# A change to a kernel

A Trainium2 kernel in raw Bass. Each change is traced through the code before it is run; then its result is given, and at the end why.

## The inputs

From the reference program:

~~~python
D_MODEL = 1024
BATCH = 1
SEQ = 512
DEPTH = 1
HEAD_DIM = 64
N_HEADS_NSA = 8
N_KV_NSA = 2
GROUP_NSA = N_HEADS_NSA // N_KV_NSA
N_HEADS_DIL = 8
ROPE_THETA = 500000.0
ROPE_DIM = HEAD_DIM // 4
CMP_BLOCK = 32
CMP_STRIDE = 16
CMP_HIDDEN = 256
SLC_BLOCK = 64
SLC_TOPK = 16
WIN_NSA = 512
DIL_CONFIGS = ((128, 1), (512, 4), (2048, 16))
BAND_BLOCK = 128
SLC_CHUNK = 64
N_EXPERTS = 32
TOP_K = 4
D_FF = D_MODEL
SWIGLU_LIMIT = 7.0
SWIGLU_ALPHA = 1.702
RMS_EPS = 1e-6
NEG_INF = -1e30
FORCE_SCORE = 1e9
Q_NSA = N_HEADS_NSA * HEAD_DIM
KV_NSA = N_KV_NSA * HEAD_DIM
Q_DIL = N_HEADS_DIL * HEAD_DIM
MIX_WIDTH = Q_NSA + Q_DIL
IN_WIDTHS = (Q_NSA, KV_NSA, KV_NSA, KV_NSA, KV_NSA, KV_NSA, KV_NSA, 3 * N_HEADS_NSA, Q_DIL, Q_DIL, Q_DIL)
IN_WIDTH = sum(IN_WIDTHS)
IN_SPLITS = tuple(int(s) for s in np.cumsum(IN_WIDTHS)[:-1])
SCALE = HEAD_DIM ** -0.5
kernel_name = "hybrid_nsa_dilated_moe_layer"
_drawn_inputs = setup_inputs
def setup_inputs(seed: int = 0) -> dict:
    key = jax.random.key(seed)
    ks = jax.random.split(key, 26)
    f32 = jnp.float32
    L = DEPTH
    def nrm(k, shape, scale):
        return jax.random.normal(k, shape, f32) * scale
    def gain(k, shape):
        return 1.0 + 0.05 * jax.random.normal(k, shape, f32)
    start = jax.random.randint(ks[2], (BATCH, 1), 0, 2048, jnp.int32)
    return {
        "x": nrm(ks[0], (BATCH, SEQ, D_MODEL), 1.0),
        "c": nrm(ks[1], (BATCH, D_MODEL), 1.0),
        "positions": start + jnp.arange(SEQ, dtype=jnp.int32)[None, :],
        "w_ada": nrm(ks[3], (L, D_MODEL, 6 * D_MODEL), D_MODEL ** -0.5),
        "b_ada": nrm(ks[4], (L, 6 * D_MODEL), 0.02),
        "g_pre_mix": gain(ks[5], (L, D_MODEL)),
        "g_post_mix": gain(ks[6], (L, D_MODEL)),
        "g_pre_ffn": gain(ks[7], (L, D_MODEL)),
        "g_post_ffn": gain(ks[8], (L, D_MODEL)),
        "w_in": nrm(ks[9], (L, D_MODEL, IN_WIDTH), D_MODEL ** -0.5),
        "cmp_pos": nrm(ks[10], (L, CMP_BLOCK, HEAD_DIM), 0.1),
        "w_cmp_k1": nrm(ks[11], (L, CMP_BLOCK * HEAD_DIM, CMP_HIDDEN), (CMP_BLOCK * HEAD_DIM) ** -0.5),
        "w_cmp_k2": nrm(ks[12], (L, CMP_HIDDEN, HEAD_DIM), CMP_HIDDEN ** -0.5),
        "w_cmp_v1": nrm(ks[13], (L, CMP_BLOCK * HEAD_DIM, CMP_HIDDEN), (CMP_BLOCK * HEAD_DIM) ** -0.5),
        "w_cmp_v2": nrm(ks[14], (L, CMP_HIDDEN, HEAD_DIM), CMP_HIDDEN ** -0.5),
        "g_out_nsa": gain(ks[15], (L, Q_NSA)),
        "g_out_dil": gain(ks[16], (L, Q_DIL)),
        "w_o": nrm(ks[17], (L, MIX_WIDTH, D_MODEL), MIX_WIDTH ** -0.5),
        "w_router": nrm(ks[18], (L, D_MODEL, N_EXPERTS), D_MODEL ** -0.5),
        "b_router": nrm(ks[19], (L, N_EXPERTS), 0.01),
        "w_up": nrm(ks[20], (L, N_EXPERTS, D_MODEL, 2 * D_FF), D_MODEL ** -0.5),
        "b_up": nrm(ks[21], (L, N_EXPERTS, 2 * D_FF), 0.02),
        "w_down": nrm(ks[22], (L, N_EXPERTS, D_FF, D_MODEL), D_FF ** -0.5),
        "b_down": nrm(ks[23], (L, N_EXPERTS, D_MODEL), 0.02),
    }
def setup_inputs(seed=0):
    import zlib
    import numpy as np
    out = dict(_drawn_inputs(seed))
    spreads = {}
    factors = {'b_up': 6.024, 'b_down': 8.0}
    for name, (base, spread) in spreads.items():
        noise = np.random.default_rng([zlib.crc32(name.encode()), seed]).standard_normal(out[name].shape)
        drawn = base * np.exp(spread * noise) if base else spread * noise
        out[name] = __import__('jax').numpy.asarray(drawn.astype(out[name].dtype))
    for name, factor in factors.items():
        out[name] = (out[name] * factor).astype(out[name].dtype)
    return out
~~~

## The kernel

This version passes the check below. Parts that the changes do not touch are left out, as marked.

~~~python
from contextlib import ExitStack
import numpy as np
import concourse.bass as bass
from concourse import mybir
ALU = mybir.AluOpType
ACT = mybir.ActivationFunctionType
AX = mybir.AxisListType
F32 = mybir.dt.float32
BF16 = mybir.dt.bfloat16
I32 = mybir.dt.int32
U32 = mybir.dt.uint32
P = 128
SEQ = 512
D = 1024
NT = SEQ // P
KT = D // P
HD = 64
# ... lines 18 to 22 left out
SLOTS = 64
LIMIT = 7.0
ALPHA = 1.702
N_SLC, N_WIN, N_DIL = 0, 1, 2
MAGIC = 12582912.0
PAD_ROW = 1024
C_ID, C_IOTA, C_TRI, C_MB, C_MULT, C_CM, C_CV, C_US = 0, 128, 256, 384, 896, 1408, 1536, 1664
C_INVF, C_SEL4, C_RT, C_HALF, C_PADH, C_NEGP, C_I32 = 1792, 1800, 1801, 1849, 1850, 1851, 1852
C_ALL = 1884
def shape_constants():
# ... lines 33 to 40 left out
        mult = (dist >= 0) * ((dist <= 128).astype(int) + (dist % 4 == 0) + (dist % 16 == 0))
# ... lines 42 to 55 left out
    half = p // SLOTS
# ... lines 57 to 61 left out
def hybrid_layer(nc, a, out):
# ... lines 63 to 74 left out
    with ExitStack() as ctx:
        W_ALL = 53200
        arena = ctx.enter_context(nc.sbuf_tensor("arena", [P, W_ALL], F32))
        ps = ctx.enter_context(nc.psum_tensor("ps", [P, 8, 512], F32))
        def sem(name):
            return ctx.enter_context(nc.semaphore(name))
        def take(at, *shape, parts=P, dt=F32):
            n = int(np.prod(shape))
            v = arena[0:parts, at:at + (n if dt in (F32, I32, U32) else n // 2)]
            if dt != F32:
                v = v.bitcast(dt)
            if len(shape) > 1:
                names = "abcd"[:len(shape)]
                v = v.rearrange(f"p ({' '.join(names)}) -> p {' '.join(names)}",
                                **{k: s for k, s in zip(names[1:], shape[1:])})
            return v
        def bc(ap, axis, n):
            v = ap.unsqueeze(axis)
            shape = list(v.shape)
            shape[axis] = n
            return v.broadcast_to(shape)
        A_AT, B_AT, D_AT, P_AT = [0, 16384], [8192, 24576], 32768, 40960
        upw = [[take(at[par], KT, 2, 512) for at in (A_AT, B_AT)] for par in range(2)]
        dnw = take(D_AT, 2, 2, 2, D)
        stage = [take(0, NT, 512), take(2048, NT, 512)]
        xn = take(0, NT, D)
        kdup = take(4096, NT, 6, 2, HD)
# ... lines 102 to 108 stand in the diff
        xs = take(36864, NT, D)
# ... lines 110 to 115 stand in the diff
        bias_b = take(26624, 3, 3 * D, parts=32, dt=BF16)
        cur = [P_AT]
        def put(*shape, parts=P, dt=F32):
            n = int(np.prod(shape))
            v = take(cur[0], *shape, parts=parts, dt=dt)
            cur[0] += n if dt in (F32, I32, U32) else (n + 1) // 2
            return v
        cf = put(C_ALL)
        ident = cf[:, C_ID:C_ID + P]
        identb, trib, usb, onesb = [put(P, dt=BF16) for _ in range(4)]
        mb_b = put(512, dt=BF16)
# ... lines 127 to 145 left out
        gate_all, row_all = put(68), put(68)
        xg_in = cf[:, C_MB:C_MB + 512]
        gate_c, idxs_c = put(1), put(1, dt=I32)
        assert cur[0] <= W_ALL, cur[0]
        cur[0] = small_end
# ... lines 151 to 158 stand in the diff
        cvec, ctmp = put(KT), put(3, KT)
# ... lines 160 to 170 stand in the diff
        mrow = pbuf[:, 2:4, :]
        rope_t = ptb[:, 0:2, :].rearrange("p a (b c) -> p (a b) c", c=256)
        silu_c = ptb[:, 2, 0:KT * 32].rearrange("p (j n) -> p j n", n=32)
        zero = pbuf[:, 3, :]
        diag = pbuf[:, 0, :].rearrange("p (a b) -> p a b", b=P)
# ... lines 176 to 179 left out
        maskb = take(17152, NT, 32, dt=BF16)
        cnt, nch = take(17216, 32), take(17248, 32)
        scan = [take(17280, 48), take(17344, 48)]
        flat_e = take(17408, NT, 32)
        prod = take(17664, 16, 32)
# ... lines 185 to 191 stand in the diff
        at_ring = {item: n for n, item in enumerate(RING)}
        IN_COLS = [(0, 512), (512, 1024), (1024, 1304), (1304, 1816), (1816, 2328), (2328, 2840)]
        def ring_view(n):
            kind, m = RING[n]
            v = ring[n % 2]
            if kind == "c1":
# ... lines 198 to 210 stand in the diff
        vt_ps, vt_sb, row_sb, modc_ps, modc_sb = [sem(n) for n in ("vt_ps", "vt_sb", "row_sb", "modc_ps", "modc_sb")]
        chain, achain, pchain = sem("dve_chain"), sem("act_chain"), sem("pool_chain")
        silu_e, silu_ready, trig_in, trig_ready = [sem(n) for n in ("silu_e", "silu_ready", "trig_in", "trig_ready")]
        sumsq, ms_ready, root_ready = [sem(n) for n in ("sumsq", "ms_ready", "root_ready")]
        xn_ready, tile_tr, ev_dve, ev_act = [sem(n) for n in ("xn_ready", "tile_tr", "ev_dve", "ev_act")]
        pj_ps, pj_ev, roped, tg_ps, tg_ev, ab_ready = [
            sem(n) for n in ("pj_ps", "pj_ev", "roped", "tg_ps", "tg_ev", "ab_ready")]
# ... lines 218 to 228 stand in the diff
        gx_in, gx_out = sem("gx_in"), sem("gx_out")
        a_in, b_in = [sem("a_in0"), sem("a_in1")], [sem("b_in0"), sem("b_in1")]
        d_in = [sem("d_in0"), sem("d_in1")]
        biasw_in = [sem("biasw_in0"), sem("biasw_in1")]
        sel_ready, sel_ps, idx_ready, gathered, moved, xg_tr, xgT_ready = [
            sem(n) for n in ("sel_ready", "sel_ps", "idx_ready", "gathered", "moved", "xg_tr", "xgT_ready")]
        up_a, up_b, glu_ready, sig_ready, act_ready, act_tr, actT_ready, dn_a, dn_b, y_ready, scattered, turn = [
            sem(n) for n in ("up_a", "up_b", "glu_ready", "sig_ready", "act_ready", "act_tr", "actT_ready", "dn_a", "dn_b",
                             "y_ready", "scattered", "pool_turn")]
        fin_in, fin_ready, out_done, tail_chain = [sem(n) for n in ("fin_in", "fin_ready", "out_done", "tail_chain")]
        PJ = {n: NT * n for n in range(6)}
        GROUPS = [("qraw", j) for j in range(4)] + [("qrot", j) for j in range(4)] + \
                 [("dup", j) for j in range(6)] + [("kwin", j) for j in range(2)] + \
# ... lines 242 to 249 stand in the diff
            sp.dma_start(cf[:, :], consts[:, :]).then_inc(consts_in, 16)
            sp.dma_start(cvec[:, :], c_d.rearrange("a (p j) -> (a p) j", j=KT)).then_inc(c_in, 16)
            vecs = [("b_ada", 48), ("g_pre_mix", 8), ("g_post_mix", 8), ("g_pre_ffn", 8), ("g_post_ffn", 8),
                    ("g_out_nsa", 4), ("g_out_dil", 4)]
            row = 0
            for name, n in vecs:
                sp.dma_start(vr[row:row + n, :], a[name].rearrange("l (r q) -> (l r) q", q=P)).then_inc(vec_in, 16)
                row += n
            sp.dma_start(cposr, a["cmp_pos"][0].rearrange("(m s) d -> m (s d)", s=2)).then_inc(vec_in, 16)
            for i in range(NT):
                sp.dma_start(xs[:, i, :], x_d[i * P:(i + 1) * P, :]).then_inc(x_in, 16)
                if i == 0:
                    sp.dma_start(posi[:, :], pos_d.rearrange("a (i p) -> p (a i)", p=P),
                                 allow_slow_non_contiguous=True).then_inc(pos_in, 16)
                    sp.dma_start(brow[:, :], a["b_router"].broadcast_to([P, 32])).then_inc(brow_in, 16)
# ... lines 265 to 271 stand in the diff
                    slot_used(n - 2)
                if kind == "ada":
                    src = w_ada[:, :, m * 512:(m + 1) * 512]
                elif kind == "in":
                    src = w_in[:, :, IN_COLS[m][0]:IN_COLS[m][1]]
                elif kind == "c1":
                    src = w_c1[m]
                else:
                    src = w_o[:, :, m * 512:(m + 1) * 512]
                sp.dma_start(ring_view(n), src).then_inc(ring_in[n % 2], 16)
# ... lines 282 to 287 left out
            def load_up(y, par, e, dst):
                src = w_up[y][:, bass.ds(e, 1)] if not isinstance(e, int) else w_up[y][:, e:e + 1]
# ... lines 290 to 292 left out
            def load_dn(y, e):
                src = w_dn[y][:, bass.ds(e, 1)] if not isinstance(e, int) else w_dn[y][:, e:e + 1]
                for h in range(2):
                    sp.dma_start(dnw[:, y, h], src[:, :, h].rearrange("p e q n -> p (e q) n")).then_inc(d_in[y], 16)
# ... lines 297 to 303 stand in the diff
            load_up(1, 0, 0, upw[0][1])
            for i in range(NT):
                sp.wait_ge(x2_ready, i + 1)
                sp.dma_start(x2_d[i * P:(i + 1) * P, :], xs[:, i, :]).then_inc(x2_out, 16)
            for i in range(NT):
                sp.wait_ge(xn_ready, NT + i + 1)
                sp.dma_start(xn2_d[2 * i * P:2 * (i + 1) * P, :].rearrange("(p h) n -> p (h n)", h=2), xn2[:, i, :])\
                  .then_inc(xn2_out, 16)
            sp.wait_ge(x2_out, 16 * NT)
# ... lines 313 to 353 left out
        def _(pool):
# ... lines 355 to 359 left out
            for dst, at, n in ((identb, C_ID, P), (trib, C_TRI, P), (usb, C_US, P), (mb_b, C_MB, 512), (cm_b, C_CM, P)):
                pool.tensor_copy(dst, cf[:, at:at + n]).then_inc(bconst, 1)
# ... lines 362 to 365 left out
                if part < 2:
                    pool.tensor_tensor(bias_f[:, :], bias_f[:, :], bias_b[:, part, :], ALU.subtract)\
                        .then_inc(bias_split, 1)
                    pool.wait_ge(bias_split, 2 * part + 2)
# ... lines 370 to 382 stand in the diff
                .then_inc(scattered, 16)
            pool.wait_ge(scattered, 16)
            pool.wait_ge(xn2_out, 16 * NT)
            def gather():
# ... lines 387 to 411 left out
        def _(act_e):
            links = [0]
            def link(ins):
                links[0] += 1
                ins.then_inc(achain, 1)
                act_e.wait_ge(achain, links[0])
# ... lines 418 to 423 stand in the diff
                act_e.wait_ge(sumsq, before + 1)
            act_e.wait_ge(c_in, 16)
            act_e.activation(ctmp[:, 0, :], cvec, ACT.Exp, scale=-1.0).then_inc(silu_e, 1)
# ... lines 427 to 433 left out
            def tile_evac(base, dst, ab):
                for kt in range(1, KT, 2):
                    act_e.wait_ge(tile_tr, base + kt + 1)
                    act_e.activation(dst[:, kt, :], ps[:, kt % 4, :], ACT.Identity, bias=ab[1][:, kt:kt + 1] if ab[1]
                                     is not None else 0.0, scale=ab[0][:, kt:kt + 1]).then_inc(ev_act, 1)
            act_e.wait_ge(ab_ready, 1)
            tile_evac(TILE_H, hT, (ab1[:, 0:8], ab1[:, 8:16]))
            def proj_evac(n):
                for i in range(NT):
# ... lines 443 to 458 left out
                    elif n == 2:
# ... lines 460 to 464 left out
                        act_e.activation(sg[:, i, :], b[:, 256:280], ACT.Exp, scale=-1.0).then_inc(pj_ev, 1)
                    else:
                        act_e.activation(v_dil[:, i, :], b, ACT.Copy).then_inc(pj_ev, 1)
# ... lines 468 to 470 left out
            act_e.activation(gel_u, ps[:, 0, 0:256], ACT.Copy).then_inc(gel_in, 1)
            act_e.wait_ge(gel_in, 2)
            act_e.activation(gel_e, gel_t, ACT.Exp, scale=-2.0 * float(np.sqrt(2.0 / np.pi))).then_inc(gel_out, 1)
# ... lines 474 to 512 stand in the diff
                act_e.activation(xn2[:, i, :], xs[:, i, :], ACT.Square, accum_out=st[:, 0, i:i + 1]).then_inc(sumsq, 1)
            root(NORM_H)
            act_e.wait_ge(ab_ready, 2)
            tile_evac(TILE_2, hT, (ab2[:, 0:8], ab2[:, 8:16]))
            act_e.wait_ge(gx_in, 1)
            act_e.activation(gk, gk, ACT.Exp).then_inc(gx_out, 1)
            def spread(turns):
                act_e.wait_ge(xg_tr, turns)
                for kt in range(KT):
                    src = ps[:, 2, (kt % 4) * P + (kt // 4) * SLOTS:(kt % 4) * P + (kt // 4) * SLOTS + SLOTS]
                    ins = act_e.activation(xgT[:, kt, :], src, ACT.Identity, bias=ab2[:, 8 + kt:9 + kt],
                                           scale=ab2[:, kt:kt + 1])
# ... lines 525 to 542 left out
        def _(v):
            links = [0]
            def link(ins):
                links[0] += 1
                ins.then_inc(chain, 1)
                v.wait_ge(chain, links[0])
            def rstd(norm, n, width):
                ss, ms, rt_, r, t = [st[:, row, 0:n] for row in range(5)]
                v.wait_ge(sumsq, SQ_BEFORE[norm + 1])
                if norm == NORM_Y:
                    link(v.tensor_tensor(ss, ss, st[:, 0, n:2 * n], ALU.add))
                v.tensor_scalar(ms, ss, 1.0 / width, EPS, ALU.mult, ALU.add).then_inc(ms_ready, 1)
                v.wait_ge(root_ready, norm + 1)
                link(v.reciprocal(r, rt_))
                link(v.tensor_tensor(t, r, r, ALU.mult))
                link(v.tensor_tensor(t, t, ms, ALU.mult))
                link(v.tensor_scalar(t, t, -0.5, 1.5, ALU.mult, ALU.add))
                link(v.tensor_tensor(r, r, t, ALU.mult))
# ... lines 561 to 609 left out
            def tile_evac(base, dst, ab):
                for kt in range(0, KT, 2):
                    v.wait_ge(tile_tr, base + kt + 1)
                    v.tensor_scalar(dst[:, kt, :], ps[:, kt % 4, :], ab[0][:, kt:kt + 1],
                                    ab[1][:, kt:kt + 1] if ab[1] is not None else None, ALU.mult,
                                    ALU.add if ab[1] is not None else ALU.bypass).then_inc(ev_dve, 1)
# ... lines 616 to 628 left out
            def group_evac(g):
                kind, j = GROUPS[g]
                v.wait_ge(tg_ps, g + 1)
                b = ps[:, 4 + g % 4, :]
                if kind in ("qraw", "qrot", "qdil"):
                    dst = {"qraw": qraw, "qrot": qrot, "qdil": qdil}[kind][:, j, :]
# ... lines 635 to 640 left out
                else:
                    dst = kslc[:, j - 4, :] if kind == "dup" else kwin[:, j, :] if kind == "kwin" else kdil[:, j, :]
# ... lines 643 to 669 left out
            for q in range(4):
                src = bass.AP(kc.tensor, kc.offset + q * SEQ, [[kc.ap[0][0], P], [2, 16], [16, 31]])
# ... lines 672 to 684 left out
            for g in range(2):
                src = bc(hps[:, :, 64 + 32 * g:96 + 32 * g], 2, 4)
# ... lines 687 to 696 left out
            v.tensor_tensor(p_view, s_view, bc(m32, 2, 32), ALU.add).then_inc(sc_in, 1)
            v.wait_ge(sc_exp, 1)
            link(v.tensor_reduce(l32, p_view, AX.X, ALU.add))
            link(v.reciprocal(l32, l32))
            sg4 = sg.rearrange("p i (h t) -> p i h t", t=3)
            link(v.tensor_tensor(sc8[:, 2], sc8[:, 1], sg4[:, :, :, 0], ALU.mult))
            link(v.tensor_tensor(p_view, p_view, bc(g32, 2, 32), ALU.mult))
            valid = cf[:, C_CV:C_CV + P].rearrange("p (i c) -> p i c", c=32)
            v.tensor_tensor(p_cmp.rearrange("p i (h c) -> p i h c", c=32), p_cmp.rearrange("p i (h c) -> p i h c", c=32),
# ... lines 706 to 714 stand in the diff
            v.wait_ge(modc_sb, 2)
            link(v.scalar_tensor_tensor(out=ab2[:, 0:8], in0=modc[:, 32:40], scalar=1.0, in1=vt[:, 64:72],
                                        op0=ALU.add, op1=ALU.mult))
# ... lines 718 to 778 stand in the diff
                    if n:
                        v.wait_ge(diag_ps, n)
                    for q in range(4):
                        kt = 4 * half + q
                        ins = v.tensor_scalar(diag[:, q, :], ident, modc[:, col + kt:col + kt + 1], None, ALU.mult)
                    ins.then_inc(diag_ready, 1)
                    v.wait_ge(diag_ps, n + 1)
# ... lines 786 to 798 stand in the diff
            for i in range(NT):
                v.tensor_scalar(xn2[:, i, :], xs[:, i, :], st[:, 3, i:i + 1], None, ALU.mult).then_inc(xn_ready, 1)
            tile_evac(TILE_2, hT, (ab2[:, 0:8], ab2[:, 8:16]))
            v.wait_ge(logit_ps, 1)
            link(v.tensor_tensor(lg, ps[:, 4, 0:P].rearrange("p (i e) -> p i e", e=32), bc(brow, 1, NT), ALU.add))
# ... lines 804 to 826 left out
            for s in range(5):
                src, dst = scan[s % 2], scan[(s + 1) % 2]
# ... lines 829 to 934 left out
        def _(pe):
# ... lines 936 to 940 left out
            def arrived(item):
                n = at_ring[item]
                pe.wait_ge(ring_in[n % 2], 16 * (n // 2 + 1))
                return ring_view(n)
# ... lines 945 to 964 left out
            def turn_tiles(base, src, ready, count):
                for kt in range(KT):
                    if kt >= 4:
                        pe.wait_ge((ev_dve, ev_act)[kt % 2], (base + kt - 4) // 2 + 1)
                    for i in range(NT):
                        if kt == 0:
                            pe.wait_ge(ready, count(i))
                        ins = pe.transpose(ps[:, kt % 4, i * P:(i + 1) * P], src[:, i, kt * P:(kt + 1) * P], ident)
                    ins.then_inc(tile_tr, 1)
# ... lines 974 to 987 left out
            def turn_group(g):
                kind, j = GROUPS[g]
                if g >= 4:
                    pe.wait_ge(tg_ev, g - 3)
                for i in range(NT):
                    if kind == "dup":
                        src = kdup[:, i, j].rearrange("p u d -> p (u d)")
                    else:
                        buf = stage[{"qraw": 0, "qrot": 0, "kwin": 1, "qdil": 0, "kdil": 1}[kind]]
                        src = buf[:, i, j * P:(j + 1) * P]
# ... lines 998 to 1053 left out
            for odd in range(2):
                for pair in range(4):
                    h = 2 * pair + odd
                    off = HD * odd
                    for i in range(NT):
                        at = (i % 2) * 256 + h * 32
                        ins = pe.matmul(ps[:, 4 + i // 2, at:at + 32], qraw[off:off + HD, pair, i * P:(i + 1) * P],
                                        kcT[off:off + HD, h // 4, :], start=False, stop=(odd == 1 and pair == 3),
                                        skip_group_check=True)
                if odd == 0:
                    ins.then_inc(row_turn, 1)
                    pe.wait_ge(row_turn, 1)
            ins.then_inc(sc_ps, 1)
            pe.wait_ge(pc_ready, 1)
            for g in range(2):
                for i in range(NT):
# ... lines 1070 to 1106 stand in the diff
                    pe.wait_ge(pt_dve, u + 1)
# ... lines 1108 to 1163 stand in the diff
                    ins = pe.matmul(ps[:, 4, 32 * i:32 * (i + 1)], hT[:, kt, i * P:(i + 1) * P], wr[:, kt, :],
                                    start=(kt == 0), stop=(kt == KT - 1))
            ins.then_inc(logit_ps, 1)
            pe.wait_ge(mask_ready, 1)
# ... lines 1168 to 1190 left out
            with pe.Fori(0, N_EXP // 2) as e2:
                for par in range(2):
# ... lines 1193 to 1195 left out
                    with pe.Fori(0, chunks) as j:
# ... lines 1197 to 1202 left out
                        for y in range(2):
                            pe.wait_ge((a_in, b_in)[y][par], weights_here * 2)
                            for h in range(2):
                                col = 1024 * h + 512 * y
# ... lines 1207 to 1251 left out
~~~

## The check

Each version is built for the chip and then run in the instruction-level simulator with its race detector on. The run must end, and the outputs must be finite and agree with the reference within bounds. A version can fail by a data race, a semaphore race, a deadlock, NaN or inf, wrong values, a read of memory that it has not written, or a refusal by the build. The simulator fills memory that was never written with NaN and refuses most reads of bytes that still belong to an earlier tile.

## Change 1, to the kernel above

~~~diff
--- before.py
+++ after.py
@@ -102,7 +102,7 @@
         ring = [take(8192, 4096), take(12288, 4096)]
         qraw, qrot, qdil, kdil = [take(16384 + 2048 * n, 4, SEQ) for n in range(4)]
         kslc, kwin = take(24576, 2, SEQ), take(25600, 2, SEQ)
-        o_all = take(26624, NT, D)
+        yrows = take(26624, NT, D)
         kc = take(26624, 4, SEQ)
         blk = take(30720, 16, 4, 32)
         hT = take(32768, KT, SEQ)
@@ -110,6 +110,9 @@
         gel_u, gel_t, gel_e = take(0, 256), take(256, 256), take(512, 256)
         hidT, hidv = take(768, 2, P), take(1024, 2, 2, 4, 32)
         p_cmp = take(2048, NT, 256)
+        osq = take(4096, KT, SEQ)
+        probs = take(26624, 4, 2, SEQ)
+        oT = hT
         pcT = take(3072, 2, NT, P)
         w2k, w2v = take(7168, 2, 2, HD), take(7424, 2, HD)
         bias_f = take(4096, 3 * D, parts=32)
@@ -151,8 +154,7 @@
         v_slc, v_win, v_dil = put(NT, P), put(NT, P), put(NT, 512)
         pbuf = put(4, 512)
         ptb = put(3, 512)
-        negm, lsum, osc = put(96), put(24, 4), put(2, 2, 4)
-        otmp = put(2, 4, HD)
+        negm, lsum, scl = put(96), put(96), put(4, 2)
         sg = put(NT, 24)
         vt, modc, posT = put(88), put(48), put(16)
         ab1 = put(16)
@@ -160,11 +162,12 @@
         posi, posf = put(NT, dt=I32), put(NT)
         ang, trig, rk = put(NT, 8), put(2, NT, 8), put(2, NT, 8)
         brow = put(32)
-        st = put(6, 8)
+        st, orstd = put(6, 8), put(8)
         kcT, vc4 = put(2, 32), put(2, HD)
         sc8 = put(3, 4, 8)
         wr, ones_f = put(KT, 32), put(P)
         assert cur[0] <= W_ALL - 1, cur[0]
+        pT = pbuf.rearrange("p (s h) k -> p s h k", h=2)
         gbm = ptb[:, 0:2, :].rearrange("p a b -> p (a b)")
         vr = pbuf[0:88, 0, 0:P]
         cposr = pbuf[0:16, 1, 0:P]
@@ -185,7 +188,7 @@
         gk, gres = take(18176, NT, TOP_K), take(18192, NT, TOP_K)
         gsum = take(18208, NT)
         ghi = take(18216, 3, 16, dt=BF16)
-        xn2 = o_all
+        xn2 = yrows
         yfin, x2fin = take(0, NT, D), take(4096, NT, D)
         RING = [("ada", n) for n in range(4)] + [("in", n) for n in range(6)] + [("c1", 0), ("c1", 1)] + \
                [("ada", n) for n in range(4, 12)] + [("wo", 0), ("wo", 1)]
@@ -198,13 +201,16 @@
                 return v.rearrange("p (m n) -> p m n", n=256)
             w = IN_COLS[m][1] - IN_COLS[m][0] if kind == "in" else 512
             return v[:, 0:KT * w].rearrange("p (k n) -> p k n", n=w)
-        heads = [(ty, h) for ty in range(3) for h in range(8)]
-        UNITS = 4 * len(heads)
-        DIL_U = 4 * 16
+        units = [(ty, pr, i) for pr in range(4) for ty in (N_SLC, N_WIN) for i in range(NT)] + \
+                [(N_DIL, pr, i) for pr in range(4, 8) for i in range(NT)]
+        UNITS, DIL_U = len(units), 32
+        def pair_end(pr):
+            return 8 * (pr + 1) if pr < 4 else DIL_U + 4 * (pr - 3)
+        pair_last = {pair_end(pr) - 1: pr for pr in range(8)}
         consts_in, x_in, vec_in, c_in, pos_in, brow_in, w2_in, bias_in, wr_in = [
             sem(n) for n in ("consts_in", "x_in", "vec_in", "c_in", "pos_in", "brow_in", "w2_in", "bias_in", "wr_in")]
         ring_in = [sem("ring_in0"), sem("ring_in1")]
-        ada_ps, o_scaled, gb_sb, routed = [sem(n) for n in ("ada_ps", "o_scaled", "gb_sb", "routed")]
+        ada_ps, gb_sb, routed = [sem(n) for n in ("ada_ps", "gb_sb", "routed")]
         row_turn = sem("row_turn")
         bconst, zeroed, bias_split, bias_out = [
             sem(n) for n in ("bconst", "zeroed", "bias_split", "bias_out")]
@@ -218,11 +224,12 @@
         gate_e, blk_ready, blk_zero, hid_u, gel_in, gel_out, hid_ready, hid_tr, hid_sb, cv_ps, cv_sb = [
             sem(n) for n in ("gate_e", "blk_ready", "blk_zero", "hid_u", "gel_in", "gel_out", "hid_ready", "hid_tr",
                              "hid_sb", "cv_ps", "cv_sb")]
-        sc_ps, sc_in, sc_exp, pc_ready, pc_tr, pc_sb, oc_ps, oc_sb = [
-            sem(n) for n in ("sc_ps", "sc_in", "sc_exp", "pc_ready", "pc_tr", "pc_sb", "oc_ps", "oc_sb")]
-        qk_done, neg_ready, exp_done, mul_done, tr_done, pt_dve, pt_act, pv_done, o_ev, o_add = [
-            sem(n) for n in ("qk_done", "neg_ready", "exp_done", "mul_done", "tr_done", "pt_dve", "pt_act", "pv_done",
-                             "o_ev", "o_add")]
+        sc_ps, sc_in, sc_exp, pc_ready, pc_tr, pc_sb = [
+            sem(n) for n in ("sc_ps", "sc_in", "sc_exp", "pc_ready", "pc_tr", "pc_sb")]
+        qk_done, neg_ready, exp_done, scl_ready, scaled_act, scaled_pool, tr_done, pt_dve, pt_act, pv_done, o_ev, o_sq = [
+            sem(n) for n in ("qk_done", "neg_ready", "exp_done", "scl_ready", "scaled_act", "scaled_pool", "tr_done",
+                             "pt_dve", "pt_act", "pv_done", "o_ev", "o_sq")]
+        osum_ps, orstd_ready, y_nsa, y_sum = [sem(n) for n in ("osum_ps", "orstd_ready", "y_nsa", "y_sum")]
         diag_ready, diag_ps, wo_ps, x2_ready, x2_out, xn2_out, logit_ps, mask_ready, count_ps, ctab_ready = [
             sem(n) for n in ("diag_ready", "diag_ps", "wo_ps", "x2_ready", "x2_out", "xn2_out", "logit_ps",
                              "mask_ready", "count_ps", "ctab_ready")]
@@ -242,8 +249,8 @@
                  [("qdil", j) for j in range(4)] + [("kdil", j) for j in range(4)]
         at_group = {g: n for n, g in enumerate(GROUPS)}
         NORM_X, NORM_O, NORM_Y, NORM_H, NORM_F = range(5)
-        SQ_BEFORE = [0, 4, 12, 20, 24]
-        TILE_H, TILE_Y, TILE_2 = 0, 8, 16
+        SQ_BEFORE = [0, 4, 4, 12, 16]
+        TILE_H, TILE_2 = 0, 8
         block = ctx.enter_context(nc.Block())
         @block.sync
         def _(sp):
@@ -265,7 +272,7 @@
             def slot_used(n):
                 kind, m = RING[n]
                 done, count = {"ada": (ada_ps, m + 1), "in": (pj_ps, NT * (m + 1)), "c1": (hid_u, 1),
-                               "wo": (wo_ps, NT * (m + 1))}[kind]
+                               "wo": (wo_ps, 2 * NT * (m + 1))}[kind]
                 sp.wait_ge(done, count)
             for n, (kind, m) in enumerate(RING):
                 if n >= 2:
@@ -297,7 +304,7 @@
             def load_bias(par, e):
                 src = bias_d[bass.ds(e, 1)] if not isinstance(e, int) else bias_d[e:e + 1]
                 sp.dma_start(biasw[:, par, :], src.rearrange("e s n -> (e s) n")).then_inc(biasw_in[par], 16)
-            sp.wait_ge(oc_sb, 4)
+            sp.wait_ge(osum_ps, 1)
             load_up(0, 0, 0, upw[0][0])
             slot_used(len(RING) - 2)
             slot_used(len(RING) - 1)
@@ -370,13 +377,14 @@
             pool.dma_start(bias_d, bias_b).then_inc(bias_out, 16)
             pool.wait_ge(bias_out, 16)
             pool.memset(blk[:, :, :, 31:32], 0.0).then_inc(blk_zero, 1)
-            for hd in range(16):
-                ty, h = heads[hd]
-                pool.wait_ge(o_ev, hd + 1)
-                dst = o_all[:, :, h * HD:(h + 1) * HD]
-                pool.tensor_tensor(dst, dst, otmp[:, hd % 2], ALU.add).then_inc(o_add, 1)
-                pool.wait_ge(o_add, hd + 1)
-            pool.wait_ge(o_scaled, 8)
+            for u, (ty, pr, i) in enumerate(units):
+                w = P * (i + 1)
+                pool.wait_ge(scl_ready, u + 1)
+                for h in (range(2) if ty == N_DIL else (1,)):
+                    pb = probs[:, u % 4, h, 0:w]
+                    ins = pool.tensor_scalar(pb, pb, scl[:, u % 4, h:h + 1], None, ALU.mult)
+                ins.then_inc(scaled_pool, 1)
+            pool.wait_ge(pv_done, UNITS)
             pool.memset(zero, 0.0).then_inc(zeroed, 1)
             pool.wait_ge(zeroed, 1)
             pool.dma_start(moe_d.rearrange("(r p) n -> p r n", p=P), bc(zero, 1, (2 * SEQ + 2 * P) // P))\
@@ -418,6 +426,8 @@
             def root(norm):
                 act_e.wait_ge(ms_ready, norm + 1)
                 act_e.activation(st[:, 2, :], st[:, 1, :], ACT.Sqrt).then_inc(root_ready, 1)
+                if norm == NORM_O:
+                    act_e.wait_ge(orstd_ready, 1)
             junk = pbuf[:, 1, :]
             def square(src, col, before):
                 act_e.activation(junk, src, ACT.Square, accum_out=st[:, 0, col:col + 1]).then_inc(sumsq, 1)
@@ -474,39 +484,54 @@
             act_e.wait_ge(sc_in, 1)
             act_e.activation(p_cmp, p_cmp, ACT.Exp).then_inc(sc_exp, 1)
             def exps(u):
-                i = u % 4
+                ty, pr, i = units[u]
                 w = P * (i + 1)
                 act_e.wait_ge(neg_ready, u + 1)
                 if u >= 4:
                     act_e.wait_ge(tr_done, u - 3)
-                if u < DIL_U:
-                    act_e.activation(pbuf[:, u % 4, 0:w], ps[:, u % 4, 0:w], ACT.Exp, bias=negm[:, u:u + 1],
-                                     accum_out=lsum[:, u // 4, i:i + 1]).then_inc(exp_done, 1)
-                else:
-                    act_e.activation(pbuf[:, u % 4, 0:w], ps[:, u % 4, 0:w], ACT.Exp, bias=negm[:, u:u + 1])\
-                        .then_inc(exp_done, 1)
+                for h in range(2):
+                    n = 2 * u + h
+                    ins = act_e.activation(probs[:, u % 4, h, 0:w], ps[:, u % 2 * 2 + h, 0:w], ACT.Exp,
+                                           bias=negm[:, n:n + 1],
+                                           accum_out=lsum[:, n:n + 1] if ty != N_DIL else None)
+                ins.then_inc(exp_done, 1)
+            def scale_first(u):
+                ty, pr, i = units[u]
+                if ty != N_DIL:
+                    act_e.wait_ge(scl_ready, u + 1)
+                    pb = probs[:, u % 4, 0, 0:P * (i + 1)]
+                    act_e.activation(pb, pb, ACT.Copy, scale=scl[:, u % 4, 0:1]).then_inc(scaled_act, 1)
+            def pair_squares(pr):
+                act_e.wait_ge(pv_done, pair_end(pr))
+                act_e.activation(osq[:, pr, :], ps[:, 6 + pr % 2, :], ACT.Square).then_inc(o_sq, 1)
             exps(0)
             exps(1)
-            for u in range(UNITS):
+            scale_first(0)
+            exps(2)
+            scale_first(1)
+            for u, (ty, pr, i) in enumerate(units):
+                if u + 3 < UNITS:
+                    exps(u + 3)
                 if u + 2 < UNITS:
-                    exps(u + 2)
-                if u >= DIL_U:
-                    w = P * (u % 4 + 1)
+                    scale_first(u + 2)
+                if ty == N_DIL:
+                    w = P * (i + 1)
                     act_e.wait_ge(tr_done, u + 1)
-                    act_e.wait_ge(pv_done, u - 2)
-                    act_e.activation(ptb[:, u % 3, 0:w], ps[:, 4 + u % 2, 0:w], ACT.Copy).then_inc(pt_act, 1)
-            act_e.wait_ge(o_ev, len(heads))
-            act_e.wait_ge(o_add, 16)
-            act_e.wait_ge(tr_done, UNITS)
-            for half in range(2):
+                    act_e.wait_ge(pv_done, u - 1)
+                    act_e.activation(pT[:, u % 2, :, 0:w], ps[:, 4:6, 0:w], ACT.Copy).then_inc(pt_act, 1)
+                if u - 2 in pair_last:
+                    pair_squares(pair_last[u - 2])
+            pair_squares(7)
+            root(NORM_O)
+            for n in range(2):
                 for i in range(NT):
-                    square(o_all[:, i, half * 512:(half + 1) * 512], half * 4 + i, SQ_BEFORE[NORM_O] + half * 4 + i)
-            root(NORM_O)
-            tile_evac(TILE_Y, hT, (vt[:, 80:88], None))
-            for i in range(NT):
-                act_e.wait_ge(wo_ps, NT + i + 1)
-                for m in range(2):
-                    square(ps[:, 2 * i + m, :], 4 * m + i, SQ_BEFORE[NORM_Y] + 2 * i + m)
+                    act_e.wait_ge(wo_ps, 8 * n + i + 1)
+                    act_e.activation(yrows[:, i, 512 * n:512 * (n + 1)], ps[:, i, :], ACT.Copy, scale=orstd[:, i:i + 1])\
+                        .then_inc(y_nsa, 1)
+            for n in range(2):
+                for i in range(NT):
+                    act_e.wait_ge(y_sum, 4 * n + i + 1)
+                    square(yrows[:, i, 512 * n:512 * (n + 1)], 4 * n + i, SQ_BEFORE[NORM_Y] + 4 * n + i)
             root(NORM_Y)
             for i in range(NT):
                 act_e.wait_ge(x2_ready, i + 1)
@@ -706,9 +731,6 @@
                             bc(valid, 2, 8), ALU.mult).then_inc(pc_ready, 1)
             v.wait_ge(pc_tr, 1)
             v.tensor_copy(pcT, ps[:, 6:8, :].rearrange("p g (i q) -> p g i q", i=NT)).then_inc(pc_sb, 1)
-            for i in range(NT):
-                v.wait_ge(oc_ps, 1)
-                v.tensor_copy(o_all[:, i, 0:512], ps[:, i, :]).then_inc(oc_sb, 1)
             for n in range(4, 12):
                 ada_rows(n)
             ada_cols(4, 12)
@@ -718,61 +740,6 @@
             v.tensor_copy(ab2[:, 8:16], modc[:, 24:32]).then_inc(ab_ready, 1)
             link(v.tensor_tensor(modc[:, 16:24], modc[:, 16:24], vt[:, 56:64], ALU.mult))
             link(v.tensor_tensor(modc[:, 40:48], modc[:, 40:48], vt[:, 72:80], ALU.mult))
-            def row_max(u):
-                w = P * (u % 4 + 1)
-                v.wait_ge(qk_done, u + 1)
-                v.tensor_reduce(negm[:, u:u + 1], ps[:, u % 4, 0:w], AX.X, ALU.max, negate=True).then_inc(neg_ready, 1)
-            def weigh(u):
-                i = u % 4
-                w = P * (i + 1)
-                v.wait_ge(exp_done, u + 1)
-                pb = pbuf[:, u % 4, 0:w]
-                v.tensor_tensor_reduce(pb, pb, cf[:, C_MULT + (3 - i) * P:C_MULT + 512], 1.0, 0.0, ALU.mult, ALU.add,
-                                       lsum[:, u // 4, i:i + 1]).then_inc(mul_done, 1)
-            def pt_evac(u):
-                w = P * (u % 4 + 1)
-                v.wait_ge(tr_done, u + 1)
-                if u >= 3:
-                    v.wait_ge(pv_done, u - 2)
-                v.tensor_copy(ptb[:, u % 3, 0:w], ps[:, 4 + u % 2, 0:w]).then_inc(pt_dve, 1)
-            def o_evac(hd):
-                ty, h = heads[hd]
-                v.wait_ge(pv_done, 4 * hd + 4)
-                if hd < 16:
-                    v.wait_ge(exp_done, 4 * hd + 4)
-                else:
-                    v.wait_ge(mul_done, 4 * (hd - 16) + 4)
-                r = osc[:, 0, hd % 2, :]
-                link(v.reciprocal(r, lsum[:, hd, :]))
-                src = ps[:, 6 + hd % 2, 0:256].rearrange("p (i d) -> p i d", d=HD)
-                if ty == N_DIL:
-                    v.tensor_tensor(o_all[:, :, 512 + h * HD:512 + (h + 1) * HD], src, bc(r, 2, HD), ALU.mult)\
-                        .then_inc(o_ev, 1)
-                    return
-                s = osc[:, 1, hd % 2, :]
-                link(v.tensor_tensor(s, r, sg4[:, :, h, ty + 1], ALU.mult))
-                if hd >= 2:
-                    v.wait_ge(o_add, hd - 1)
-                v.tensor_tensor(otmp[:, hd % 2], src, bc(s, 2, HD), ALU.mult).then_inc(o_ev, 1)
-            for u in range(3):
-                row_max(u)
-            for u in range(UNITS):
-                if u + 3 < UNITS:
-                    row_max(u + 3)
-                if u >= DIL_U:
-                    weigh(u)
-                else:
-                    pt_evac(u)
-                if u % 4 == 1 and u > 4:
-                    o_evac(u // 4 - 1)
-            o_evac(len(heads) - 1)
-            rstd(NORM_O, 8, 512)
-            for half in range(2):
-                for i in range(NT):
-                    o = o_all[:, i, half * 512:(half + 1) * 512]
-                    v.tensor_scalar(o, o, st[:, 3, half * 4 + i:half * 4 + i + 1], None, ALU.mult)\
-                        .then_inc(o_scaled, 1)
-            tile_evac(TILE_Y, hT, (vt[:, 80:88], None))
             for m, col in enumerate((16, 40)):
                 for half in range(2):
                     n = 2 * m + half
@@ -786,13 +753,77 @@
                     dst = (gbm, gbf)[m][:, half * 512:(half + 1) * 512]
                     v.tensor_copy(dst, ps[:, 4, :]).then_inc(gb_sb, 1)
                     v.wait_ge(gb_sb, n + 1)
+            def row_max(u):
+                w = P * (units[u][2] + 1)
+                b = u % 2 * 2
+                v.wait_ge(qk_done, u + 1)
+                v.tensor_reduce(negm[:, 2 * u:2 * u + 2], ps[:, b:b + 2, 0:w], AX.X, ALU.max, negate=True)\
+                    .then_inc(neg_ready, 1)
+            def sums(u):
+                ty, pr, i = units[u]
+                v.wait_ge(exp_done, u + 1)
+                ls = lsum[:, 2 * u:2 * u + 2]
+                if ty == N_DIL:
+                    for h in range(2):
+                        pb = probs[:, u % 4, h, 0:P * (i + 1)]
+                        ins = v.tensor_tensor_reduce(pb, pb, cf[:, C_MULT + (3 - i) * P:C_MULT + 512], 1.0, 0.0,
+                                                     ALU.mult, ALU.add, lsum[:, 2 * u + h:2 * u + h + 1])
+                    link(ins)
+                if u >= 4:
+                    v.wait_ge(scaled_pool, u - 3)
+                    if u < DIL_U + 4:
+                        v.wait_ge(scaled_act, u - 3)
+                dst = scl[:, u % 4, :]
+                if ty == N_DIL:
+                    v.reciprocal(dst, ls).then_inc(scl_ready, 1)
+                else:
+                    link(v.reciprocal(dst, ls))
+                    v.tensor_tensor(dst, dst, sg4[:, i, 2 * pr:2 * pr + 2, ty + 1], ALU.mult).then_inc(scl_ready, 1)
+            def pt_evac(u):
+                ty, pr, i = units[u]
+                if ty == N_DIL:
+                    return
+                w = P * (i + 1)
+                v.wait_ge(tr_done, u + 1)
+                if u >= 2:
+                    v.wait_ge(pv_done, u - 1)
+                v.tensor_copy(pT[:, u % 2, :, 0:w], ps[:, 4:6, 0:w]).then_inc(pt_dve, 1)
+            def pair_out(pr):
+                v.wait_ge(pv_done, pair_end(pr))
+                v.tensor_scalar(oT[:, pr, :], ps[:, 6 + pr % 2, :], vt[:, 80 + pr:81 + pr], None, ALU.mult)\
+                    .then_inc(o_ev, 1)
+            row_max(0)
+            row_max(1)
+            sums(0)
+            row_max(2)
+            sums(1)
+            for u in range(UNITS):
+                pt_evac(u)
+                if u + 3 < UNITS:
+                    row_max(u + 3)
+                if u + 2 < UNITS:
+                    sums(u + 2)
+                if u - 2 in pair_last:
+                    pair_out(pair_last[u - 2])
+            pair_out(7)
+            v.wait_ge(osum_ps, 1)
+            link(v.tensor_copy(st[:, 0, :], ps[:, 7, 0:8]))
+            rstd(NORM_O, 8, 512)
+            v.tensor_copy(orstd, st[:, 3, :]).then_inc(orstd_ready, 1)
+            v.wait_ge(orstd_ready, 1)
+            for n in range(2):
+                for i in range(NT):
+                    v.wait_ge(wo_ps, 8 * n + 4 + i + 1)
+                    v.wait_ge(y_nsa, 4 * n + i + 1)
+                    y = yrows[:, i, 512 * n:512 * (n + 1)]
+                    v.scalar_tensor_tensor(out=y, in0=ps[:, 4 + i, :], scalar=orstd[:, 4 + i:5 + i], in1=y,
+                                           op0=ALU.mult, op1=ALU.add).then_inc(y_sum, 1)
             rstd(NORM_Y, 4, D)
-            v.wait_ge(wo_ps, 2 * NT)
-            for i in range(NT):
-                y = o_all[:, i, :]
-                link(v.scalar_tensor_tensor(out=y.rearrange("p (m n) -> p m n", m=2), in0=ps[:, 2 * i:2 * i + 2, :],
-                                            scalar=st[:, 3, i:i + 1], in1=gbm.rearrange("p (m n) -> p m n", m=2),
-                                            op0=ALU.mult, op1=ALU.mult))
+            v.wait_ge(y_sum, 2 * NT)
+            for i in range(NT):
+                y = yrows[:, i, :]
+                link(v.scalar_tensor_tensor(out=y, in0=y, scalar=st[:, 3, i:i + 1], in1=gbm, op0=ALU.mult,
+                                            op1=ALU.mult))
                 v.tensor_tensor(xs[:, i, :], xs[:, i, :], y, ALU.add).then_inc(x2_ready, 1)
             v.wait_ge(x2_ready, NT)
             rstd(NORM_H, 4, D)
@@ -1070,37 +1101,35 @@
                     ins = pe.transpose(ps[:, 6 + g, i * P:(i + 1) * P], p_cmp[:, i, g * P:(g + 1) * P], ident)
             ins.then_inc(pc_tr, 1)
             pe.wait_ge(pc_sb, 1)
-            for r in range(4):
-                for g in range(2):
-                    for i in range(NT):
-                        h = 4 * g + r
-                        ins = pe.matmul(ps[:, i, h * HD:(h + 1) * HD], pcT[32 * r:32 * r + 32, g, i, :],
-                                        vc4[32 * r:32 * r + 32, g, :], start=True, stop=True)
-                if r < 3:
-                    ins.then_inc(row_turn, 1)
-                    pe.wait_ge(row_turn, r + 2)
-            ins.then_inc(oc_ps, 1)
             for n in range(4, 12):
                 ada(n)
                 if n > 4:
                     ada_t(n - 1)
             ada_t(11)
             pe.wait_ge(modc_sb, 2)
-            pe.wait_ge(oc_sb, 4)
+            for m in range(2):
+                for half in range(2):
+                    pe.wait_ge(diag_ready, 2 * m + half + 1)
+                    for q in range(4):
+                        ins = pe.matmul(ps[:, 4, q * P:(q + 1) * P], ones_f, diag[:, q, :], start=True, stop=True)
+                    ins.then_inc(diag_ps, 1)
+            pe.wait_ge(gb_sb, 4)
             def qk(u):
-                ty, h = heads[u // 4]
-                i = u % 4
+                ty, pr, i = units[u]
                 w = P * (i + 1)
-                if u >= 4:
-                    pe.wait_ge(exp_done, u - 3)
-                off = HD * (h % 2)
-                q = (qdil if ty == N_DIL else qrot)[off:off + HD, h // 2, i * P:(i + 1) * P]
-                k = (kslc[off:off + HD, h // 4], kwin[off:off + HD, h // 4], kdil[off:off + HD, h // 2])[ty][:, 0:w]
-                pe.matmul(ps[:, u % 4, 0:w], q, k, start=True, stop=False)
-                if ty == N_DIL:
-                    ins = pe.matmul(ps[:, u % 4, 0:w], identb, mb_b[:, (3 - i) * P:512], start=False, stop=True)
-                else:
-                    ins = pe.matmul(ps[:, u % 4, i * P:w], identb, trib, start=False, stop=True)
+                if u >= 2:
+                    pe.wait_ge(exp_done, u - 1)
+                b = u % 2 * 2
+                for h in range(2):
+                    rows = slice(HD * h, HD * h + HD)
+                    q = (qdil[rows, pr - 4] if ty == N_DIL else qrot[rows, pr])[:, i * P:(i + 1) * P]
+                    k = (kdil[rows, pr - 4] if ty == N_DIL else (kslc, kwin)[ty][rows, pr // 2])[:, 0:w]
+                    pe.matmul(ps[:, b + h, 0:w], q, k, start=True, stop=False)
+                for h in range(2):
+                    if ty == N_DIL:
+                        ins = pe.matmul(ps[:, b + h, 0:w], identb, mb_b[:, (3 - i) * P:512], start=False, stop=True)
+                    else:
+                        ins = pe.matmul(ps[:, b + h, i * P:w], identb, trib, start=False, stop=True)
                 ins.then_inc(qk_done, 1)
             def copied(u):
                 if u < DIL_U:
@@ -1108,56 +1137,77 @@
                 else:
                     pe.wait_ge(pt_act, u - DIL_U + 1)
             def turn(u):
+                pe.wait_ge(scaled_pool, u + 1)
                 if u < DIL_U:
-                    pe.wait_ge(exp_done, u + 1)
-                else:
-                    pe.wait_ge(mul_done, u - DIL_U + 1)
-                if u >= 2:
-                    copied(u - 2)
-                for kb in range(u % 4 + 1):
-                    ins = pe.transpose(ps[:, 4 + u % 2, kb * P:(kb + 1) * P], pbuf[:, u % 4, kb * P:(kb + 1) * P], ident)
+                    pe.wait_ge(scaled_act, u + 1)
+                if u >= 1:
+                    copied(u - 1)
+                for h in range(2):
+                    for kb in range(units[u][2] + 1):
+                        cols = slice(kb * P, (kb + 1) * P)
+                        ins = pe.transpose(ps[:, 4 + h, cols], probs[:, u % 4, h, cols], ident)
                 ins.then_inc(tr_done, 1)
+            turns = [1]
             def pv(u):
-                ty, h = heads[u // 4]
-                hd, i = u // 4, u % 4
+                ty, pr, i = units[u]
+                bank = 6 + pr % 2
                 copied(u)
-                if i == 0 and hd >= 2:
-                    pe.wait_ge(o_ev, hd - 1)
-                val, col = ((v_slc, h // 4 * HD), (v_win, h // 4 * HD), (v_dil, h * HD))[ty]
+                if (u == 0 or u - 1 in pair_last) and pr >= 2:
+                    pe.wait_ge(o_ev, pr - 1)
+                    pe.wait_ge(o_sq, pr - 1)
+                if ty == N_SLC and i == 0:
+                    for h in range(2):
+                        r = 32 * (pr % 2 * 2 + h)
+                        ins = pe.matmul(ps[64 * h:64 * h + 64, bank, :], vc4[r:r + 32, pr // 2, :],
+                                        pcT[r:r + 32, pr // 2].rearrange("p i q -> p (i q)"), start=True, stop=False,
+                                        skip_group_check=True)
+                        ins.then_inc(row_turn, 1)
+                        turns[0] += 1
+                        pe.wait_ge(row_turn, turns[0])
                 for kb in range(i + 1):
-                    ins = pe.matmul(ps[:, 6 + hd % 2, i * HD:(i + 1) * HD], ptb[:, u % 3, kb * P:(kb + 1) * P],
-                                    val[:, kb, col:col + HD], start=(kb == 0), stop=(kb == i))
+                    for h in range(2):
+                        hd = 2 * pr + h
+                        val = v_dil[:, kb, (hd - 8) * HD:(hd - 7) * HD] if ty == N_DIL else \
+                            (v_slc, v_win)[ty][:, kb, pr // 2 * HD:(pr // 2 + 1) * HD]
+                        ins = pe.matmul(ps[64 * h:64 * h + 64, bank, i * P:(i + 1) * P], val,
+                                        pT[:, u % 2, h, kb * P:(kb + 1) * P], start=(ty == N_DIL and kb == 0),
+                                        stop=(ty != N_SLC and kb == i), skip_group_check=True)
                 ins.then_inc(pv_done, 1)
-            for u in range(3):
+            for u in range(2):
                 qk(u)
+            qk(2)
             for u in range(UNITS):
-                if u + 3 < UNITS:
-                    qk(u + 3)
                 turn(u)
                 if u:
                     pv(u - 1)
+                if u + 3 < UNITS:
+                    qk(u + 3)
             pv(UNITS - 1)
-            turn_tiles(TILE_Y, o_all, o_scaled, lambda i: 8)
-            for m in range(2):
-                for half in range(2):
-                    pe.wait_ge(diag_ready, 2 * m + half + 1)
-                    for q in range(4):
-                        ins = pe.matmul(ps[:, 4, q * P:(q + 1) * P], ones_f, diag[:, q, :], start=True, stop=True)
-                    ins.then_inc(diag_ps, 1)
-            pe.wait_ge(gb_sb, 4)
+            pe.wait_ge(o_sq, 8)
+            pe.wait_ge(o_ev, 8)
+            for grp in range(2):
+                for i in range(NT):
+                    for j in range(4):
+                        ins = pe.matmul(ps[:, 7, grp * 4 + i:grp * 4 + i + 1], osq[:, grp * 4 + j, i * P:(i + 1) * P],
+                                        ones_f[:, 0:1], start=(j == 0), stop=(j == 3))
+            ins.then_inc(osum_ps, 1)
+            for n in range(2):
+                w = arrived(("wo", n))
+                for grp in range(2):
+                    for i in range(NT):
+                        if n:
+                            pe.wait_ge((y_nsa, y_sum)[grp], i + 1)
+                        elif grp and i == 3:
+                            pe.wait_ge(orstd_ready, 1)
+                        for j in range(4):
+                            kt = grp * 4 + j
+                            ins = pe.matmul(ps[:, 4 * grp + i, :], oT[:, kt, i * P:(i + 1) * P], w[:, kt, :],
+                                            start=(j == 0), stop=(j == 3))
+                        ins.then_inc(wo_ps, 1)
+            pe.wait_ge(x2_ready, NT)
+            turn_tiles(TILE_2, xn2, xn_ready, lambda i: NT + i + 1)
             pe.wait_ge(ev_dve, 8)
             pe.wait_ge(ev_act, 8)
-            for n in range(2):
-                w = arrived(("wo", n))
-                for i in range(NT):
-                    for kt in range(KT):
-                        ins = pe.matmul(ps[:, 2 * i + n, :], hT[:, kt, i * P:(i + 1) * P], w[:, kt, :],
-                                        start=(kt == 0), stop=(kt == KT - 1))
-                    ins.then_inc(wo_ps, 1)
-            pe.wait_ge(x2_ready, NT)
-            turn_tiles(TILE_2, xn2, xn_ready, lambda i: NT + i + 1)
-            pe.wait_ge(ev_dve, 12)
-            pe.wait_ge(ev_act, 12)
             pe.wait_ge(wr_in, 16)
             for i in range(NT):
                 for kt in range(KT):
~~~

### Trace

1. The hunks in order.
 - `o_all` is renamed `yrows` at 26624. New views are `osq` at 4096, `probs` at 26624, `oT = hT`, and `pT` over `pbuf`.
 - `osc` and `otmp` go. `scl` and `orstd` come, and `lsum` becomes 96 wide.
 - `units` replaces `heads`, 48 units with `DIL_U` 32. Semaphores, `SQ_BEFORE` and `TILE_2` change.
 - SP: the `wo` slot count doubles, and the first `load_up` waits on `osum_ps`.
 - Pool: per-unit scaling of `probs`.
 - ACT: exps, first-head scaling, squares of pairs, first half of the projection.
 - DVE: the diag block moves before attention. `sums`, `pair_out` and the projection sum are new, and `pt_evac` is rewritten.
 - PE: compressed values fold into `pv`. Output is transposed, in banks 6 and 7. `wo` is split by group over banks 0 to 7.

2. Memory overlaps. `probs` is 4·2·512 = 4096 words, 26624 to 30720, over `kc` and the front of `bias_b`. ACT's first write waits `neg_ready`, which DVE raises after its reads of `kc` in program order. Pool reaches its scaling loop only after `pool.wait_ge(bias_out, 16)`, but ACT does not wait for Pool there. The order between the `bias_b` store and `kc`/`blk` is in lines left out; both old aliases needed it already. `osq` spans 4096 to 8192, over `kdup`, `w2k`, `w2v` and `bias_f`. Its first write waits `pv_done` 8, after PE's use of these and Pool's scaling. The ring starts at 8192.

3. Does `load_up(0, 0, 0, upw[0][0])` overwrite 0 to 8192 too early? `pcT` (3072 to 4096) is last read in `pv` of pair 3, and `osq` by the sixteen groups' matmuls whose last raises `osum_ps`. Both precede the wait's release. `upw[0][1]` at 16384 waits for both `wo` slots: 8 and 16, against 2·2·4 = 16 increments. Closed.

4. `pbuf` is shared by `mrow`, `diag`, `pT`, `junk` and `zero`. The diag loop ends with `v.wait_ge(gb_sb, n + 1)`, before any `pt_evac`. Pool's memset of row 3 waits `pv_done` 48, the last read of `pT`. `junk` follows `wo_ps`. `gbm` in `ptb[:, 0:2]` now lives through attention, and attention no longer writes `ptb`. The definition of `gbf` is left out; it is now written earlier, and it had to survive the expert phase before. No printed line shows a conflict.

5. First trips. PE runs qk(0), qk(1), then qk(2) on `exp_done` 1. DVE does maxima 0 and 1, sums 0, maximum 2, sums 1. ACT does exps 0 and 1, scale 0, exps 2, scale 1. turn(0) needs `scaled_pool` 1 and `scaled_act` 1, both reachable. qk(3) then needs `exp_done` 2, present. ACT's exps(3) needs `neg_ready` 4, from row_max(3) after pt_evac(0). No cycle.

6. Middle trip u = 32. turn(32) waits `scaled_pool` 33 and copied(31), which is `pt_dve` 32. pv(31) precedes qk(35), which waits `exp_done` 34. ACT's exps(35) needs that qk, then ACT copies unit 32 on `tr_done` 33 and `pv_done` 31. turn(33) needs `pt_act` 1, from that copy. `sums(35)` waits `scaled_act` 32, exactly its total; u = 36 skips it. Last: turn(47) needs `pt_act` 15, and pv(47) needs 16. Closed.

7. Slots. `probs` slot u % 4 is rewritten after `tr_done` u−3, meaning unit u−4 turned. `scl` slot u % 4 waits for both scalers of u−4. `pT` slot u % 2 waits `pv_done` u−1, meaning u−2 used. Banks 4 and 5 wait copied(u−1). Score banks wait `exp_done` u−1, and ACT's exp itself follows DVE's maximum.

8. Accumulation. For pair 0, the compressed matmuls write 64 partitions each of bank 6 with `start=True` over all 512 columns. The Trainium skill's PSUM page says this clears only the written quadrants of the bank and sets bits for these columns, so head 1 does not disturb head 0. Later slices use no start and add. For dilated units a start at i = 1 clears bits of finished columns, not data. Different row tiles into one bank are separated by `row_turn`: starting from 1, each matmul raises and waits 2, 3 and so on. Row 32·(pr%2·2+h) matches head 2·pr+h in `vc4` and `pcT`.

9. Pair reuse. pr = 2 waits `o_ev` 1 and `o_sq` 1 (bank 6 from pair 0), issued in iteration 9, while pv(16) comes at iteration 17. pr = 7 waits 6, from pair 5, issued at iteration 41. Closed.

10. Does anything order the two evacuations? ACT's `pair_squares` and DVE's `pair_out` both wait only `pv_done, pair_end(pr)` and read the same bank 6 + pr % 2 over all partitions. For pair 7 both are released by 48. The Trainium skill's PSUM page counts two engines reading one bank and quadrant at once as a collision on silicon. It changes no bytes by memory ordering rules: both are reads, to different outputs. Whether the simulator's detector counts read against read is not shown. This stays open, the main risk.

11. Norms. `sumsq` totals are X 4, Y 12, H 16, matching the new list. For O, DVE copies bank 7 to `st` row 0, and ACT's added `orstd_ready` wait holds its next accumulation back. The sum matmul takes `osq` columns as tokens, giving [token, grp·4+i]. Bank 7 is rewritten only after `o_sq` 8 and `o_ev` 8, and by `wo` at grp 1, i = 3 after `orstd_ready`.

12. Projection. For n = 0 ACT waits `wo_ps` i+1 and DVE 4+i+1; for n = 1 PE waits `y_nsa` and `y_sum` i+1 before reusing banks. DVE reads `yrows` after `y_nsa`, ACT squares after `y_sum`, and DVE overwrites after `sumsq` 12. `TILE_2` = 8 fits `ev_dve` 4 after the first tile; kt = 4 waits 5, and the end waits 8.

13. Operands. Pool touches only SBUF. `ACT.Copy` with a per-partition `scale` is new; the ScalarE page allows a `[128,1]` pointer scale. `row_max` reads two banks into two columns. The 32-row, 64-column matmul starts at legal positions. Space shrinks: 528 words go, 16 come.

14. Weighing. Every slot, count and alias on printed lines closes. The riskiest new access is the joint read of banks 6 and 7; its reuse by PE is closed by `pe.wait_ge(o_sq, pr - 1)` and the `o_ev` wait. If reads against reads are flagged, it fails as a bank conflict; otherwise the version is forecast to pass.

Verdict before the run: it passes the check (chance of passing: 66 in 100).

### Result

The version failed with a data race.

~~~text
PsumBankConflict: PSUM bank conflict (core 0): Activation READ(ps) and the earlier DVE READ(ps) both use PSUM bank 6, partitions 0-31, and nothing orders them: the earlier instruction is DVE instruction #208 and engine Activation is only synchronized with DVE instructions through #207.
Prior Instruction I-1516 : DVE TensorScalarPtr wait:S[pv_done]>=8 out=[dt.float32@arena_set+32768:[[53200, 128], [1, 512]]] in=[dt.float32@ps_set+3072:[[4096, 128], [1, 512]], dt.float32@arena_set+51574:[[53200, 128], [1, 1]]] op0=AluOpType.mult reverse0=False op1=AluOpType.bypass reverse1=False apply_transpose=False is_tensor_scalar_addr=False is_scalar_tensor_tensor=False is_tensor_tensor_scan=False negate_second_output=False  update:S[o_ev]++1
Current Instruction I-730 : ACT Activation wait:S[pv_done]>=8 out=[dt.float32@arena_set+4096:[[53200, 128], [1, 512]]] in=[dt.float32@ps_set+3072:[[4096, 128], [1, 512]], 0, 1, 0] func=ActivationFunctionType.Square  update:S[o_sq]++1
~~~

## Trying a fix

Step 10 found this fault. Activation I-730 is `pair_squares(0)` and DVE #208, I-1516, is `pair_out(0)`. Both wait only `pv_done` 8 and read bank 6. ACT must wait for `o_ev` count `pr + 1`, which also carries `pv_done`; this orders every pair.

~~~diff
--- before.py
+++ after.py
@@ -503,5 +503,5 @@
                     act_e.activation(pb, pb, ACT.Copy, scale=scl[:, u % 4, 0:1]).then_inc(scaled_act, 1)
             def pair_squares(pr):
-                act_e.wait_ge(pv_done, pair_end(pr))
+                act_e.wait_ge(o_ev, pr + 1)
                 act_e.activation(osq[:, pr, :], ps[:, 6 + pr % 2, :], ACT.Square).then_inc(o_sq, 1)
             exps(0)
~~~

`pair_out(pr)` raises `o_ev` to `pr + 1`, so each square follows the DVE read, and PE reuse still waits for both. In iteration u ACT has already issued `exps(u + 3)` and `scale_first(u + 2)`, so DVE reaches `pair_out` without the square: no cycle. The earlier write of `gbf`, whose definition is left out, and other faults after pair 0 remain the main risk. Chance of passing: 77 in 100.

The patched version passed the check.

The pass confirms that ordering `pair_squares` after `pair_out` clears the conflict without a deadlock, and shows that nothing in the check stood behind it, the earlier `gbf` write included; the patched version was not run on a chip. The patch cures the fault. It gives up only the overlap of the two evacuations of a pair, which one bank cannot allow.

## Why change 1 failed

The deciding rule is in the Trainium skill's PSUM page: two engines on one bank and quadrant must be ordered, reads against reads included. Before the change `o_evac` on DVE was the only reader of the output banks, and PE's wait on `o_ev` kept its next writes behind that read, so no two readers could meet there.

A chip would be harmed if the reads overlap, which the shared release allows. The skill measured ScalarE-read with VectorE-read on one bank and quadrant raising `PSUM_COLLISION` on 20 of 20 executes, with colliding readers mostly getting wrong data. This kernel on a chip: not run.

The trace in hindsight. Step 10 found the exact pair, then left it open: "Whether the simulator's detector counts read against read is not shown." It treated a bank conflict as a question of bytes ("both are reads, to different outputs"), although it had just cited the page that counts reads. That page and two identical `pv_done` waits were enough to forecast the failure; step 14 should not have ranked a pass above it.

Step 9 closed bank reuse by PE through `o_ev` and `o_sq`, which is right but says nothing of DVE against ACT.

Step 3 has two slips that do not change its result. `upw[0][1]` is `take(B_AT[0], ...)`, so it starts at 8192, over the ring, and not at 16384; that is why its load waits for both `wo` slots. The sums that end in `osum_ps` are eight groups of four matmuls, not sixteen groups.

To carry over. When a change lets ScalarE and VectorE both read one PSUM bank in the same 32-partition quadrant, check that one read is ordered after the other's completion, by a direct wait or through a chain of waits. A shared wait on the matmul's semaphore alone leaves the two reads unordered, and that is a bank conflict even though nothing is written.
